# A change to a kernel

A Trainium2 kernel in raw Bass. Each change is traced through the code before it is run; then its result is given, and at the end why.

## The inputs

From the reference program:

~~~python
D_MODEL = 1024
BATCH = 1
SEQ = 512
DEPTH = 2
MEM_LEN = 256
N_MIXERS = 2
N_A = (DEPTH + N_MIXERS - 1) // N_MIXERS
N_B = DEPTH // N_MIXERS
ROPE_THETA = 10000.0
NORM_EPS = 1e-6
DA_HEADS = D_MODEL // 128
DA_QK_DIM = 64
DA_V_DIM = 2 * DA_QK_DIM
DA_Q_BLOCK = 128
DB_PAIRS = ((128, 1), (512, 4), (2048, 16))
DB_SLOTS = 8
DB_HEAD_DIM = 128
DB_Q_BLOCK = 64
XA_HEADS = 4
XA_HEAD_DIM = D_MODEL // XA_HEADS
D_FF = 4 * D_MODEL
kernel_name = 'hybrid_diff_dilated_encoder'
_drawn_inputs = setup_inputs
def setup_inputs(seed: int = 0) -> dict:
    key = jax.random.key(seed)
    ks = jax.random.split(key, 24)
    def gain(k, shape):
        return 1.0 + 0.05 * jax.random.normal(k, shape, jnp.float32)
    def weight(k, shape, fan_in):
        return jax.random.normal(k, shape, jnp.float32) * (fan_in ** -0.5)
    D = D_MODEL
    da_w = DA_HEADS * DA_V_DIM
    db_w = len(DB_PAIRS) * DB_SLOTS * DB_HEAD_DIM
    xa_w = XA_HEADS * XA_HEAD_DIM
    x = jax.random.normal(ks[0], (BATCH, SEQ, D), jnp.float32)
    mem = jax.random.normal(ks[1], (BATCH, MEM_LEN, D), jnp.float32)
    positions = (jnp.arange(SEQ, dtype=jnp.int32)[None, :]
                 + jax.random.randint(ks[2], (BATCH, 1), 0, 1024, dtype=jnp.int32))
    return {
        'x': x,
        'mem': mem,
        'positions': positions,
        'mix_pre_g': gain(ks[3], (DEPTH, D)),
        'mix_post_g': gain(ks[4], (DEPTH, D)),
        'da_w_qkv': weight(ks[5], (N_A, D, 3 * da_w), D),
        'da_lambda': 0.1 * jax.random.normal(ks[6], (N_A, 4, DA_QK_DIM), jnp.float32),
        'da_subln_g': gain(ks[7], (N_A, DA_V_DIM)),
        'da_w_o': weight(ks[8], (N_A, da_w, D), da_w),
        'db_w_qkv': weight(ks[9], (N_B, D, 3 * db_w), D),
        'db_w_o': weight(ks[10], (N_B, DB_SLOTS * DB_HEAD_DIM, D), DB_SLOTS * DB_HEAD_DIM),
        'xa_pre_g': gain(ks[11], (DEPTH, D)),
        'mem_g': gain(ks[12], (DEPTH, D)),
        'xa_wq': weight(ks[13], (DEPTH, D, xa_w), D),
        'xa_wkv': weight(ks[14], (DEPTH, D, 2 * xa_w), D),
        'xa_wo': weight(ks[15], (DEPTH, xa_w, D), xa_w),
        'xa_post_g': gain(ks[16], (DEPTH, D)),
        'ffn_pre_g': gain(ks[17], (DEPTH, D)),
        'w_up': weight(ks[18], (DEPTH, D, D_FF), D),
        'w_down': weight(ks[19], (DEPTH, D_FF, D), D_FF),
        'ffn_post_g': gain(ks[20], (DEPTH, D)),
    }
def setup_inputs(seed=0):
    import zlib
    import numpy as np
    out = dict(_drawn_inputs(seed))
    spreads = {}
    factors = {}
    for name, (base, spread) in spreads.items():
        noise = np.random.default_rng([zlib.crc32(name.encode()), seed]).standard_normal(out[name].shape)
        drawn = base * np.exp(spread * noise) if base else spread * noise
        out[name] = __import__('jax').numpy.asarray(drawn.astype(out[name].dtype))
    for name, factor in factors.items():
        out[name] = (out[name] * factor).astype(out[name].dtype)
    return out
~~~

## The kernel

This version passes the check below. Parts that the changes do not touch are left out, as marked.

~~~python
import math
from contextlib import ExitStack
import numpy as np
import concourse.bass as bass
from concourse import mybir
D = 1024
S = 512
MEM = 256
P = 128
KT = D // P
NB = 512
EPS = 1e-6
THETA = 10000.0
DA_HEADS, DA_DQ = 8, 64
LAMBDA_INIT = 0.8 - 0.6 * math.exp(-0.3 * 0)
GROUPS, DB_DH = 3, 128
HALF = 4
DIL = 4
RADIUS = 64
XA_HEADS, XA_DH = 4, 256
XB = XA_DH // P
# ... lines 22 to 35 left out
    parts, rest = [], 2 * math.pi
# ... lines 37 to 48 left out
UNITS, TOTAL_UNITS = numbered(
    ["qkv0", "o0", "kv0", "xq0", "xo0", "ff0", "qkv1a", "qkv1b", "o1", "kv1", "xq1", "xo1", "ff1"],
    [6, 2, 4, 2, 2, 4 * CHUNKS, 3 * GROUPS, 3 * GROUPS, 2, 4, 2, 2, 4 * CHUNKS])
SPLIT_NAMES = ["pre0", "o0", "mem0", "xpre0", "xo0", "fpre0", "ff0", "pre1", "o1", "mem1", "xpre1", "xo1",
               "fpre1", "ff1"]
SPLITS, _ = numbered(SPLIT_NAMES, [KT * CHUNKS if n.startswith("ff") else KT for n in SPLIT_NAMES])
STAGED_NAMES = [n for n in SPLIT_NAMES if n not in ("o0", "xo0", "o1", "xo1")]
STAGED, _ = numbered(STAGED_NAMES, [KT * CHUNKS if n.startswith("ff") else KT for n in STAGED_NAMES])
STAT_NAMES = ["pre0", "mem0", "mix0", "xpre0", "xa0", "fpre0", "ff0",
              "pre1", "mem1", "mix1", "xpre1", "xa1", "fpre1", "ff1"]
STATS, _ = numbered(STAT_NAMES, [1] * len(STAT_NAMES))
STAT_BEFORE = {"pre0": UNITS["qkv0"] + 1, "ff0": UNITS["qkv1a"], "pre1": UNITS["qkv1a"] + 1, "ff1": TOTAL_UNITS}
# ... lines 61 to 71 left out
POOLED = {n: 4 if n[:2] in ("mi", "xa", "ff") else KT for n in STAT_NAMES}
def summed(name, k=None):
    before = sum(POOLED[n] - 1 for n in STAT_NAMES[:STATS[name]])
# ... lines 75 to 77 left out
def banks_out(u, m, ii=0, nb=4):
    return ii * 4 + (4 * (u // 2) + (m + 1) * (4 // nb))
def residue(ap, r):
    return ap.rearrange("p (l r) -> p r l", r=DIL)[:, r]
def build(nc, x, mem, positions, gains, consts, lam, subln_g, da_w_qkv, da_w_o, db_w_qkv, db_w_o,
# ... lines 83 to 86 left out
    AX = mybir.AxisListType
    def tiles(w):
        return w.rearrange("(r a p) (n c) -> r n p a c", a=2, p=P, c=NB)
    with ExitStack() as ctx:
        def sb(name, shape, dt=f32, scope=ctx):
            return scope.enter_context(nc.sbuf_tensor(name, shape, dt))
        def sem(name):
            return ctx.enter_context(nc.semaphore(name))
        x_sb = sb("x_sb", [P, KT, S])
        y_sb = sb("y_sb", [P, KT, S])
        act_hi = sb("act_hi", [P, KT, S], f32r)
        act_lo = sb("act_lo", [P, KT, S], f32r)
# ... lines 99 to 105 left out
        stage = sb("stage", [P, 2, S])
        half = sb("half", [P, 2, S])
# ... lines 108 to 113 left out
        ones = sb("ones", [P, P])
        ident = sb("ident", [P, P])
        phase4 = sb("phase4", [P, DIL])
        eps = sb("eps", [P, 1])
        rstd_cols = sb("rstd_cols", [P, 2 * DIL])
        small = sb("small", [P, 2, 8])
# ... lines 120 to 132 left out
            v0 = sb("v0", [P, S // P, D], scope=scope)
# ... lines 134 to 136 left out
            v1 = sb("v1", [P, GROUPS, S // P, HALF * P], scope=scope)
        with ExitStack() as scope:
            xq = sb("xq", [P, KT, S], scope=scope)
            xk = sb("xk", [P, KT, MEM], scope=scope)
            xv = sb("xv", [P, MEM // P, D], scope=scope)
# ... lines 142 to 144 left out
            mem_sq = sb("mem_sq", [P, KT, MEM], scope=scope)
# ... lines 146 to 149 left out
        ps = ctx.enter_context(nc.psum_tensor("ps", [P, 8, NB], f32))
# ... lines 151 to 155 left out
        bank_out = [sem("bank_out0"), sem("bank_out1")]
        hi_ready = sem("hi_ready")
        lo_ready = sem("lo_ready")
# ... lines 159 to 168 left out
        rope_done = sem("rope_done")
        sub_sq = sem("sub_sq")
        sub_stat = sem("sub_stat")
        sub_ln = sem("sub_ln")
# ... lines 173 to 187 left out
        lam_sums = sem("lam_sums")
# ... lines 189 to 196 stand in the diff
                self.lag = 3 if narrow else 2
                self.n = heads * self.steps
                self.e, self.p = (el_sb, plT_sb) if wide else (ex_sb, pxT_sb) if narrow else (e_sb, pT_sb)
                self.scores = sem(name + "_scores")
                self.taken = sem(name + "_taken")
# ... lines 202 to 223 stand in the diff
            return gain[:, n, k:k + 1]
        def wait_added(engine, post, k):
            by_dve, count = additions(post, k)
            engine.wait_ge(x_ready_dve if by_dve else x_ready, count)
# ... lines 228 to 373 left out
        def _(act):
            def heads_of(g, ii=0):
                act.wait_ge(raw_loaded[g % 4], ii * 32 + 16 * (g // 4 + 1))
                if g >= 2:
                    v, j = divmod(g - 2, 4)
                    if j < 3:
                        act.wait_ge(pair_used, ii * 6 + (3 * v + j + 1))
                    else:
# ... lines 382 to 388 stand in the diff
                    if between:
                        between(j)
                for m in range(5):
                    if m == 0 and u + 1 < TOTAL_UNITS:
                        heads_of(4 * u + 4, ii)
                    if m == 0 and tables_of is not None:
# ... lines 395 to 405 stand in the diff
                    if squares_at is not None:
# ... lines 407 to 413 stand in the diff
                nc.scalar.activation(rstd[:, 0:width], ps[:, stat_bank(name), 0:width], ACT.Ln,
                                     bias=eps[:, 0:1], scale=1.0 / D).then_inc(ln_done, 1)
                act.wait_ge(ln_done, n + 1)
                nc.scalar.activation(rstd[:, 0:width], rstd[:, 0:width], ACT.Exp,
                                     scale=-0.5).then_inc(rstd_ready, 1)
# ... lines 419 to 438 left out
            def sines(layer):
# ... lines 440 to 442 left out
                nc.scalar.activation(sin_sb[:, 0, :], source[:, 2, :], ACT.Sin, scale=cst[:, s:s + 1]).then_inc(tables, 1)
# ... lines 444 to 451 stand in the diff
                            act.wait_ge(a.turned, t - a.lag)
                        exp(a, t)
                    if a.lag <= t < a.n + a.lag:
                        n = t - a.lag
                        act.wait_ge(a.turned, n + 1)
                        if n >= 2:
                            act.wait_ge(a.weighed, n - 1)
                        nc.scalar.activation(a.p[:, n % 2, 0:a.blocks * P], a.turned_all(n),
                                             ACT.Copy).then_inc(a.pT, 1)
                    for after, event in events:
                        h, off = divmod(t - after, a.steps)
                        if off == 0 and 1 <= h <= a.heads:
                            event(a, h - 1)
            def exp_diff(a, t):
                for c in range(2):
                    nc.scalar.activation(a.e[:, t % (a.lag + 1), c * S:(c + 1) * S], ps[:, a.score_bank(t) + c, :], ACT.Exp,
# ... lines 468 to 474 stand in the diff
                w = a.blocks * P
                nc.scalar.activation(a.e[:, t % 3, 0:w], a.e[:, t % 3, 0:w], ACT.Exp,
                                     bias=small[:, t % 2, 2:3], scale=-1.0,
                                     accum_out=small[:, t % 2, 4:5]).then_inc(a.exps, 1)
            def by_token(ap):
                return ap.rearrange("p (l r) -> p r l", r=DIL)
            def by_column(ap):
# ... lines 482 to 492 stand in the diff
                    if h == 0:
                        act.wait_ge(att_l[0].o_out, k + 1)
                        nc.scalar.activation(act_hi[:, k, :], y_sb[:, k, :], ACT.Copy).then_inc(hi_ready, 1)
                return event
            def diff_out(a, h):
# ... lines 498 to 510 stand in the diff
                                     scale=-0.5).then_inc(sub_rstd, 1)
            def diff_head(a, h):
                act.wait_ge(sub_y, h + 1)
                nc.scalar.activation(act_hi[:, h, :], y_sb[:, h, :], ACT.Copy).then_inc(hi_ready, 1)
# ... lines 515 to 521 stand in the diff
                renew("pre0", k, lambda k: act.wait_ge(x_loaded[k // 2], 16))
# ... lines 523 to 527 left out
            nc.scalar.activation(lam_w[:, 2:4], lam_w[:, 0:2], ACT.Exp).then_inc(lam_exp, 1)
            for n in range(1, 4):
                unit(u + n)
# ... lines 531 to 538 stand in the diff
                        u = UNITS["qkv1a" if h == 0 else "qkv1b"]
                        unit(u, lambda m: root("pre1") if m == 0 and h == 0 else None,
                             done=3 if h == 0 else 2)
# ... lines 542 to 545 left out
                        u += 2 * GROUPS
                        if h == 0:
# ... lines 548 to 558 stand in the diff
                    if j == 0:
                        act.wait_ge(mem_loaded, 16 * (layer + 1))
                        for k in range(KT):
                            nc.scalar.activation(mem_sq[:, k, :], mem_sb[:, k, :], ACT.Square).then_inc(sq_ready, 1)
# ... lines 563 to 571 left out
                for n in range(4):
                    def between(j, n=n):
                        renew(f"xpre{layer}", PLAN[4 * n + j][1], post_norm(3 * layer))
                    if n < 2:
                        copies(u + n, lambda m, n=n: xv[:, m, n * NB:(n + 1) * NB], nb=2, between=between)
                    else:
# ... lines 578 to 585 stand in the diff
                root(f"xa{layer}")
                boundary(f"fpre{layer}", 3 * layer + 1, UNITS[f"ff{layer}"])
# ... lines 588 to 620 left out
        def _(dve):
            steps = 0
            def step(ins):
# ... lines 624 to 626 left out
                dve.wait_ge(dve_step, steps)
            def rests_of(g, ii=0):
# ... lines 629 to 635 stand in the diff
                    if between:
                        between(j)
# ... lines 638 to 643 stand in the diff
                        rests_of(4 * u + 6, ii)
                    if bank and m < 4:
                        bank(m)
                    if between and m in (1, 3):
                        between(2 + m // 2)
# ... lines 649 to 663 left out
            def rest(name, k, dst_lo, hi, source):
                dve.wait_ge(hi_ready, SPLITS[name] + k + 1)
                nc.vector.tensor_tensor(dst_lo, source, hi.bitcast(f32), ALU.subtract).then_inc(lo_ready, 1)
# ... lines 667 to 750 left out
            def reduced_angles(layer):
# ... lines 752 to 754 left out
                nc.vector.tensor_scalar(r, angle, 3.1415925, -3.1415925, ALU.min, ALU.max).then_inc(angles, 1)
# ... lines 756 to 769 stand in the diff
                    if 1 <= t <= a.n:
                        probs(a, t - 1, mid)
                    for after, event in events:
# ... lines 773 to 784 stand in the diff
                w, b = a.blocks * P, a.score_bank(t)
                nc.vector.tensor_tensor_reduce(
                    out=a.e[:, t % 3, 0:w], in0=ps[:, b:b + 2, :].rearrange("p b c -> p (b c)")[:, 0:w],
                    in1=mask[:, t % DIL, :], scale=-DB_DH ** -0.5, scalar=3.0e38, op0=ALU.add, op1=ALU.min,
                    accum_out=small[:, t % 2, 2:3]).then_inc(a.taken, 1)
# ... lines 790 to 838 left out
            for n in range(4):
                dst = q0 if n < 2 else k0
                rope_banks(u + n, lambda m, dst=dst, n=n: dst[:, 4 * (n % 2) + m:4 * (n % 2) + m + 1, :],
# ... lines 842 to 864 stand in the diff
                        rest("o1", k, act_lo[:, k, :], act_hi[:, k, :], y_sb[:, k, :])
                return event
            for layer in range(2):
                if layer == 1:
                    for h in range(2):
# ... lines 870 to 878 left out
                        with dve.Fori(0, GROUPS - 1) as g:
# ... lines 880 to 892 stand in the diff
                    if j == 0:
                        dve.wait_ge(rstd_ready, STATS[f"mem{layer}"] + 1)
# ... lines 895 to 901 left out
                def planned(at):
                    i, k = PLAN[at]
                    renew(3 * layer, layer, "mix_post_g", i, f"xpre{layer}", layer, "xa_pre_g", k)
                for n in range(4):
# ... lines 906 to 911 stand in the diff
                            dve.wait_ge(rstd_ready, STATS[f"xpre{layer}"] + 1)
                        dve.wait_ge(bank_done, 4 * (u + n) + m + 1)
# ... lines 914 to 924 stand in the diff
                boundary(3 * layer + 1, layer, "xa_post_g", f"fpre{layer}", layer, "ffn_pre_g",
                         UNITS[f"ff{layer}"])
# ... lines 927 to 973 left out
                        post_normed(5, 1, "ffn_post_g", i)
# ... lines 975 to 987 stand in the diff
                        if early and k == 0:
                            pe.wait_ge(hi_ready, split + 1)
# ... lines 990 to 1019 left out
            def statistic(name, part=None, squares=sq):
                v, width = STAT_BEFORE[name], squares.shape[-1]
                bank = ps[:, stat_bank(name), 0:width]
                if part != 1:
                    if v >= 2:
                        pe.wait_ge(bank_out[v % 2], 4 * (v // 2))
                    pe.wait_ge(sq_summed, summed(name))
                    last = nc.tensor.matmul(bank, ones[:, :], squares[:, 0, :], start=True, stop=(part is None))
                if part == 1:
                    for k in range(4, KT):
                        pe.wait_ge(sq_ready, KT * STATS[name] + k + 1)
                        last = nc.tensor.matmul(bank, ones[:, :], squares[:, k, :], start=False, stop=(k == KT - 1))
                if part != 0:
                    last.then_inc(stat_done, 1)
            def sums_read(name):
                return lambda: pe.wait_ge(ln_done, STATS[name] + 1)
            def columns(v, n):
                pe.wait_ge(bank_out[v % 2], 4 * (v // 2))
                for j in range(2 * DIL):
                    tile = rstd[0:1, :]
                    tile = natural(tile, j) if j < DIL else residue(tile, j - DIL)
                    last = nc.tensor.matmul(ps[:, 4 * (v % 2) + 3, j:j + 1], tile, ones[0:1, 0:1],
# ... lines 1042 to 1055 stand in the diff
                            pe.wait_ge(a.pT, copied)
                        for b in range(a.blocks):
                            last = nc.tensor.transpose(a.turn_banks(n, b),
                                                       a.e[:, n % (a.lag + 1), b * P:(b + 1) * P], ident[:, :])
                        last.then_inc(a.turned, 1)
                    if a.lag < t <= a.n + a.lag:
                        n = t - a.lag - 1
                        pe.wait_ge(a.pT, n + 1)
                        if n % a.steps == 0:
                            o_free(n // a.steps)
                        weigh(n // a.steps, n % a.steps, n).then_inc(a.weighed, 1)
                    h, off = divmod(t - 4, a.steps)
                    if head_stat and off == 0 and 1 <= h <= a.heads:
                        head_stat(h - 1)
            def o_read(read):
                def o_free(h):
                    if h >= 2:
                        pe.wait_ge(read, h - 1)
                return o_free
            def p_of(a, n, b):
                return a.p[:, n % 2, b * P:(b + 1) * P]
            pe.wait_ge(constants, 4)
            u = UNITS["qkv0"]
            for n in range(4):
                if n == 1:
                    statistic("pre0")
                unit(u + n, act_hi, act_lo, SPLITS["pre0"], last_bank=sums_read("pre0") if n == 1 else None,
# ... lines 1083 to 1093 stand in the diff
                    last = nc.tensor.matmul(ps[:, 2 * (t % 2) + c, :], q0[r, h, s * P:(s + 1) * P], k0[r, h, :],
                                            start=True, stop=True)
# ... lines 1096 to 1133 stand in the diff
                                last = nc.tensor.matmul(ps[:, b + 1, (g - 1) * P:g * P], residue(q1[:, g, h, :], r),
                                                        residue(k1[:, g, h, :], r), start=True, stop=True)
                            return last
# ... lines 1137 to 1159 stand in the diff
                split = SPLITS[f"mem{layer}"]
                for n in range(2):
                    unit(u + n, mem_hi, mem_lo, split, tokens=natural, nb=2)
                for n in range(2, 4):
# ... lines 1164 to 1195 stand in the diff
                down = (ff_hi, ff_lo, SPLITS[f"ff{layer}"])
# ... lines 1197 to 1238 left out
~~~

## The check

Each version is built for the chip and then run in the instruction-level simulator with its race detector on. The run must end, and the outputs must be finite and agree with the reference within bounds. A version can fail by a data race, a semaphore race, a deadlock, NaN or inf, wrong values, a read of memory that it has not written, or a refusal by the build. The simulator fills memory that was never written with NaN and refuses most reads of bytes that still belong to an earlier tile.

## Change 1, to the kernel above

~~~diff
--- before.py
+++ after.py
@@ -189,8 +189,10 @@
         lam_exp = sem("lam_exp")
         out_done = sem("out_done")
         class Attention:
-            def __init__(self, name, heads, blocks, wide=False, narrow=False):
+            def __init__(self, name, heads, blocks, wide=False, narrow=False, first_bank=0):
                 self.heads, self.steps, self.blocks = heads, S // P, blocks
+                self.first_bank, self.turned_bank = first_bank, 4 - first_bank
+                self.narrow = narrow
                 self.wide = wide
                 self.single = wide
                 self.depth = 4 if narrow else 2
@@ -202,22 +204,30 @@
                 self.exps = sem(name + "_exps")
                 self.probs = sem(name + "_probs")
                 self.mid = sem(name + "_mid")
+                self.mids = 0
                 self.turned = sem(name + "_turned")
                 self.pT = sem(name + "_pT")
                 self.weighed = sem(name + "_weighed")
                 self.o_out = sem(name + "_o_out")
             def turn_banks(self, n, b):
                 if self.wide:
-                    return ps[:, 4 + b // 4, (b % 4) * P:(b % 4 + 1) * P]
-                return ps[:, 4 if self.single else 4 + n % 2, b * P:(b + 1) * P]
+                    return ps[:, self.turned_bank + b // 4, (b % 4) * P:(b % 4 + 1) * P]
+                return ps[:, self.turned_bank + n % 2, b * P:(b + 1) * P]
             def turned_all(self, n):
                 if self.wide:
-                    return ps[:, 4:6, :].rearrange("p b c -> p (b c)")[:, 0:self.blocks * P]
-                return ps[:, 4 if self.single else 4 + n % 2, 0:self.blocks * P]
+                    both = ps[:, self.turned_bank:self.turned_bank + 2, :]
+                    return both.rearrange("p b c -> p (b c)")[:, 0:self.blocks * P]
+                return ps[:, self.turned_bank + n % 2, 0:self.blocks * P]
             def score_bank(self, t):
-                return t % 4 if self.depth == 4 else 2 * (t % 2)
+                return self.first_bank + 2 * (t % 2)
+            def out_bank(self, h):
+                return self.turned_bank + 2 + h % 2
+            def narrow_scores(self, t):
+                return ps[:, t % 2, t // 2 % 2 * MEM:(t // 2 % 2 + 1) * MEM]
+            def cross_bank(self, k):
+                return (6 if k // XB % 2 else 2) + k % XB
         att_d = Attention("diff", DA_HEADS, S // P)
-        att_l = [Attention(f"dil{h}", HALF, S // P + 2, wide=True) for h in range(2)]
+        att_l = [Attention(f"dil{h}", HALF, S // P + 2, wide=True, first_bank=4 * (1 - h)) for h in range(2)]
         att_x = [Attention(f"cross{i}", XA_HEADS, MEM // P, narrow=True) for i in range(2)]
         def gcol(layer, name, k):
             n = layer * len(LAYER_GAINS) + LAYER_GAINS.index(name)
@@ -382,7 +392,7 @@
                         act.wait_ge(bank_done, ii * 8 + 4 * (v + 1))
                 nc.scalar.activation(w_hi[:, g % 2], raw[:, g % 4], ACT.Copy).then_inc(w_hi_ready, 1)
             def unit(u, bank=None, ii=0, nb=4, between=None, done=2,
-                     second=2, tables_of=None):
+                     second=2, tables_of=None, first_steps=None):
                 for j in range(2):
                     if 2 + j >= done:
                         heads_of(4 * u + 2 + j, ii)
@@ -395,11 +405,13 @@
                         sines(tables_of)
                     if m == second and u + 1 < TOTAL_UNITS:
                         heads_of(4 * u + 5, ii)
+                    if first_steps and m < first_steps[2]:
+                        attention(first_steps[0], first_steps[1], m)
                     if bank and m < nb:
                         bank(m)
                     if between and m in (1, 3):
                         between(2 + m // 2)
-            def copies(u, dst, nb=4, width=NB, scale=None, squares_at=None, between=None, second=2):
+            def copies(u, dst, nb=4, width=NB, scale=None, squares_at=None, between=None, second=2, first_steps=None):
                 def bank(m):
                     src = ps[:, 4 * (u % 2) + m, 0:width]
                     act.wait_ge(bank_done, 4 * u + (m + 1) * (4 // nb))
@@ -407,7 +419,7 @@
                         nc.scalar.activation(sq[:, squares_at + m, 0:width], src, ACT.Square).then_inc(sq_ready, 1)
                     nc.scalar.activation(dst(m), src, ACT.Copy, scale=scale(m) if scale else 1.0
                                          ).then_inc(bank_out[u % 2], 4 // nb)
-                unit(u, bank, nb=nb, between=between, second=second)
+                unit(u, bank, nb=nb, between=between, second=second, first_steps=first_steps)
             def root(name, width=S):
                 n = STATS[name]
                 act.wait_ge(stat_done, n + 1)
@@ -444,8 +456,8 @@
                 act.wait_ge(angles, 2 * layer + 2)
                 nc.scalar.activation(cos_sb[:, 0, :], source[:, 3, :], ACT.Sin).then_inc(tables, 1)
                 nc.scalar.preload_act_table_set("natural_log_exp_and_others")
-            def attention(a, exp, *events):
-                for t in range(a.n + max(e[0] for e in events) + 1):
+            def attention(a, exp, started, *events):
+                for t in range(started, a.n + max(e[0] for e in events) + 1 if events else started + 1):
                     if t < a.n:
                         act.wait_ge(a.taken, t + 1)
                         if t > a.lag:
@@ -468,7 +480,7 @@
                                          bias=small[:, t % 2, 2 + c:3 + c],
                                          accum_out=small[:, t % 2, 4 + c:5 + c]).then_inc(a.exps, 1)
             def exp_cross(a, t):
-                nc.scalar.activation(a.e[:, t % (a.lag + 1), 0:MEM], ps[:, a.score_bank(t), 0:MEM], ACT.Exp,
+                nc.scalar.activation(a.e[:, t % (a.lag + 1), 0:MEM], a.narrow_scores(t), ACT.Exp,
                                      bias=small[:, t % 2, 2:3],
                                      accum_out=small[:, t % 2, 4:5]).then_inc(a.exps, 1)
             def exp_dilated(a, t):
@@ -482,11 +494,11 @@
                 return ap.rearrange("p (r l) -> p r l", r=DIL)
             def dilated_to_y(a, h):
                 act.wait_ge(a.weighed, a.steps * (h + 1))
-                nc.scalar.activation(by_token(y_sb[:, h, :]), by_column(ps[:, 6 + h % 2, :]),
+                nc.scalar.activation(by_token(y_sb[:, h, :]), by_column(ps[:, a.out_bank(h), :]),
                                      ACT.Copy).then_inc(a.o_out, 1)
             def dilated_split(a, h):
                 act.wait_ge(a.weighed, a.steps * (h + 1))
-                nc.scalar.activation(by_token(act_hi[:, HALF + h, :]), by_column(ps[:, 6 + h % 2, :]),
+                nc.scalar.activation(by_token(act_hi[:, HALF + h, :]), by_column(ps[:, a.out_bank(h), :]),
                                      ACT.Copy).then_inc(hi_ready, 1)
             def first_half_split(k):
                 def event(a, h):
@@ -498,13 +510,13 @@
                 act.wait_ge(a.weighed, a.steps * (h + 1))
                 if h >= 2:
                     act.wait_ge(sub_stat, h - 1)
-                nc.scalar.activation(stage[:, h % 2, :], ps[:, 6 + h % 2, :], ACT.Square).then_inc(sub_sq, 1)
-                nc.scalar.activation(y_sb[:, h, :], ps[:, 6 + h % 2, :], ACT.Copy).then_inc(a.o_out, 1)
+                nc.scalar.activation(stage[:, h % 2, :], ps[:, att_d.out_bank(h), :], ACT.Square).then_inc(sub_sq, 1)
+                nc.scalar.activation(y_sb[:, h, :], ps[:, att_d.out_bank(h), :], ACT.Copy).then_inc(a.o_out, 1)
             def diff_root(a, h):
                 act.wait_ge(sub_stat, h + 1)
                 if h >= 2:
                     act.wait_ge(sub_y, h - 1)
-                nc.scalar.activation(half[:, h % 2, :], ps[:, 6 + h % 2, :], ACT.Ln, bias=eps[:, 0:1],
+                nc.scalar.activation(half[:, h % 2, :], ps[:, att_d.out_bank(h), :], ACT.Ln, bias=eps[:, 0:1],
                                      scale=1.0 / P).then_inc(sub_ln, 1)
                 act.wait_ge(sub_ln, h + 1)
                 nc.scalar.activation(half[:, h % 2, :], half[:, h % 2, :], ACT.Exp,
@@ -515,7 +527,7 @@
             def head_split(a, h):
                 act.wait_ge(a.weighed, a.steps * (h + 1))
                 for b in range(XB):
-                    nc.scalar.activation(act_hi[:, XB * h + b, :], ps[:, 6 + b, :], ACT.Copy).then_inc(hi_ready, 1)
+                    nc.scalar.activation(act_hi[:, XB * h + b, :], ps[:, a.cross_bank(XB * h + b), :], ACT.Copy).then_inc(hi_ready, 1)
             nc.scalar.preload_act_table_set("natural_log_exp_and_others")
             heads_of(0)
             for k in range(KT):
@@ -531,8 +543,8 @@
             copy_columns(u + 4, 1)
             for n in range(2):
                 copies(u + 4 + n, lambda m, n=n: v0[:, m, n * NB:(n + 1) * NB],
-                       scale=lambda m: rstd_cols[:, m:m + 1])
-            attention(att_d, exp_diff, (2, diff_out), (5, diff_root), (7, diff_head))
+                       scale=lambda m: rstd_cols[:, m:m + 1], first_steps=(att_d, exp_diff, 2) if n == 1 else None)
+            attention(att_d, exp_diff, 2, (2, diff_out), (5, diff_root), (7, diff_head))
             for layer in range(2):
                 if layer == 1:
                     for h in range(2):
@@ -548,11 +560,12 @@
                             copy_columns(u, 2)
                         for g in range(GROUPS):
                             copies(u + g, lambda m, g=g: v1[:, g, m, :],
-                                   scale=lambda m, g=g: rstd_cols[:, m + (DIL if g else 0):][:, 0:1])
+                                   scale=lambda m, g=g: rstd_cols[:, m + (DIL if g else 0):][:, 0:1],
+                                   first_steps=(att_l[h], exp_dilated, 2) if g == GROUPS - 1 else None)
                         if h == 0:
-                            attention(att_l[h], exp_dilated, (2, dilated_to_y))
+                            attention(att_l[h], exp_dilated, 2, (2, dilated_to_y))
                         else:
-                            attention(att_l[h], exp_dilated, (2, dilated_split),
+                            attention(att_l[h], exp_dilated, 2, (2, dilated_split),
                                       *[(k - 3, first_half_split(k)) for k in range(HALF)])
                 u = UNITS[f"o{layer}"]
                 def mem_squares(j):
@@ -578,8 +591,8 @@
                         copies(u + n, lambda m, n=n: xk[:, 4 * (n - 2) + m, :], width=MEM, between=between)
                 u = UNITS[f"xq{layer}"]
                 unit(u, lambda m: root(f"xpre{layer}") if m == 0 else None)
-                unit(u + 1)
-                attention(att_x[layer], exp_cross, (3, head_split))
+                unit(u + 1, first_steps=(att_x[layer], exp_cross, 3))
+                attention(att_x[layer], exp_cross, 3, (3, head_split))
                 u = UNITS[f"xo{layer}"]
                 for n in range(2):
                     copies(u + n, lambda m, n=n: y_sb[:, 4 * n + m, :], squares_at=4 * n, second=4 if n == 1 else 2)
@@ -629,7 +642,7 @@
                 dve.wait_ge(w_hi_ready, ii * 8 + (g + 1))
                 nc.vector.tensor_tensor(w_lo[:, g % 2], raw[:, g % 4], w_hi[:, g % 2].bitcast(f32),
                                         ALU.subtract).then_inc(w_lo_ready, 1)
-            def unit(u, bank=None, ii=0, between=None, done=2, ahead=2, second=2):
+            def unit(u, bank=None, ii=0, between=None, done=2, ahead=2, second=2, first_steps=None):
                 for j in range(2):
                     if 2 + j >= done:
                         rests_of(4 * u + 2 + j, ii)
@@ -638,6 +651,8 @@
                 for m in range(5):
                     if m == 0 and u + 1 < TOTAL_UNITS:
                         rests_of(4 * u + 4, ii)
+                    if m == 0 and first_steps:
+                        first_steps()
                     if m == second and u + 1 < TOTAL_UNITS:
                         rests_of(4 * u + 5, ii)
                     if m == 3 and ahead == 3:
@@ -756,14 +771,12 @@
                 dve.wait_ge(angles, 2 * layer + 1)
                 step(nc.vector.scalar_tensor_tensor(turns, r, -1.0, r, ALU.mult, ALU.max))
                 nc.vector.tensor_scalar(cosine, turns, -1.0, math.pi / 2, ALU.mult, ALU.add).then_inc(angles, 1)
-            def attention(a, take, probs, *events):
-                mids = 0
+            def attention(a, take, probs, steps, *events):
                 def mid(ins):
-                    nonlocal mids
-                    mids += 1
+                    a.mids += 1
                     ins.then_inc(a.mid, 1)
-                    dve.wait_ge(a.mid, mids)
-                for t in range(a.n + max([1] + [e[0] for e in events]) + 1):
+                    dve.wait_ge(a.mid, a.mids)
+                for t in steps:
                     if t < a.n:
                         dve.wait_ge(a.scores, t + 1)
                         take(a, t, mid)
@@ -773,12 +786,13 @@
                         h, off = divmod(t - after, a.steps)
                         if off == 0 and 1 <= h <= a.heads:
                             event(h - 1)
-            def take_max(width, count):
-                def take(a, t, mid):
-                    b = a.score_bank(t)
-                    nc.vector.tensor_reduce(small[:, t % 2, 2:2 + count], ps[:, b:b + count, 0:width], AX.X, ALU.max,
-                                            negate=True).then_inc(a.taken, 1)
-                return take
+            def take_max(a, t, mid):
+                if a.narrow:
+                    scores, count = a.narrow_scores(t), 1
+                else:
+                    scores, count = ps[:, a.score_bank(t):a.score_bank(t) + 2, :], 2
+                nc.vector.tensor_reduce(small[:, t % 2, 2:2 + count], scores, AX.X, ALU.max,
+                                        negate=True).then_inc(a.taken, 1)
             def take_masked(a, t, mid):
                 if t >= 3:
                     dve.wait_ge(a.turned, t - 2)
@@ -842,23 +856,23 @@
                            4 * n, DA_DQ // 2, scaling=scalings_at.get(n), done=3 if n else 2, ahead=3,
                            second=2 if n else 0, between=angles_between(0) if n == 0 else None)
             unit(u + 4, done=3)
-            unit(u + 5)
             dve.wait_ge(lam_exp, 1)
             step(nc.vector.tensor_tensor(lam_w[:, 4:5], lam_w[:, 3:4], lam_w[:, 2:3], ALU.subtract))
             step(nc.vector.tensor_scalar(lam_w[:, 5:6], lam_w[:, 4:5], -LAMBDA_INIT, None, ALU.add))
+            unit(u + 5, first_steps=lambda: attention(att_d, take_max, probs_diff, range(2)))
             def diff_scale(h):
                 dve.wait_ge(sub_rstd, h + 1)
                 nc.vector.scalar_tensor_tensor(y_sb[:, h, :], y_sb[:, h, :], subg[:, 1:2], half[:, h % 2, :],
                                                ALU.mult, ALU.mult).then_inc(sub_y, 1)
             def diff_rest(h):
                 rest("o0", h, act_lo[:, h, :], act_hi[:, h, :], y_sb[:, h, :])
-            attention(att_d, take_max(S, 2), probs_diff, (6, diff_scale), (8, diff_rest))
+            attention(att_d, take_max, probs_diff, range(2, att_d.n + 9), (6, diff_scale), (8, diff_rest))
             def by_token(ap):
                 return ap.rearrange("p (l r) -> p r l", r=DIL)
             def dilated_rest(h):
                 k = HALF + h
                 rest("o1", k, by_token(act_lo[:, k, :]), by_token(act_hi[:, k, :]),
-                     ps[:, 6 + h % 2, :].rearrange("p (r l) -> p r l", r=DIL))
+                     ps[:, att_l[1].out_bank(h), :].rearrange("p (r l) -> p r l", r=DIL))
             def first_half_rest(k):
                 def event(h):
                     if h == 0:
@@ -880,13 +894,16 @@
                             rope(1, bass.ds(g, 1), g)
                             rope(2, bass.ds(g + 1, 1), g)
                         rope(2 * GROUPS - 1, slice(GROUPS - 1, GROUPS), 0)
-                        for g in range(GROUPS):
-                            unit(u + 2 * GROUPS + g)
+                        a = att_l[h]
                         if h == 0:
                             dve.wait_ge(mask_step, MASK_STEPS)
-                            attention(att_l[h], take_masked, probs_plain)
+                        for g in range(GROUPS):
+                            unit(u + 2 * GROUPS + g, first_steps=None if g < GROUPS - 1 else
+                                 lambda: attention(a, take_masked, probs_plain, range(2)))
+                        if h == 0:
+                            attention(a, take_masked, probs_plain, range(2, a.n + 1))
                         else:
-                            attention(att_l[h], take_masked, probs_plain, (2, dilated_rest),
+                            attention(a, take_masked, probs_plain, range(2, a.n + 3), (2, dilated_rest),
                                       *[(k - 2, first_half_rest(k)) for k in range(HALF)])
                 u = UNITS[f"o{layer}"]
                 def mem_rests(j):
@@ -906,6 +923,7 @@
                     unit(u + n, between=lambda j, n=n: planned(4 * n + j))
                 planned(16)
                 u = UNITS[f"xq{layer}"]
+                a = att_x[layer]
                 for n in range(2):
                     def queries(m, n=n):
                         if n == 0 and m == 0:
@@ -914,11 +932,12 @@
                         nc.vector.scalar_tensor_tensor(xq[:, 4 * n + m, :], ps[:, 4 * ((u + n) % 2) + m, :],
                                                        XA_DH ** -0.5, rstd[:, :], ALU.mult, ALU.mult
                                                        ).then_inc(bank_out[(u + n) % 2], 1)
-                    unit(u + n, queries)
+                    unit(u + n, queries, first_steps=None if n == 0 else
+                         lambda: attention(a, take_max, probs_plain, range(3)))
                 def head_rests(h):
                     for k in range(XB * h, XB * (h + 1)):
-                        rest(f"xo{layer}", k, act_lo[:, k, :], act_hi[:, k, :], ps[:, 6 + k % XB, :])
-                attention(att_x[layer], take_max(MEM, 1), probs_plain, (3, head_rests))
+                        rest(f"xo{layer}", k, act_lo[:, k, :], act_hi[:, k, :], ps[:, a.cross_bank(k), :])
+                attention(a, take_max, probs_plain, range(3, a.n + 4), (3, head_rests))
                 for n in range(2):
                     unit(UNITS[f"xo{layer}"] + n)
                 dve.wait_ge(rstd_ready, STATS[f"xa{layer}"] + 1)
@@ -975,13 +994,15 @@
         @block.tensor
         def _(pe):
             def unit(u, hi, lo, split, ii=0, split_ii=0, tokens=None, nb=4, width=NB, last_bank=None, before=None,
-                     early=False):
+                     early=False, after_first=None):
                 s = 4 * (u % 2)
                 if u >= 2:
                     pe.wait_ge(bank_out[u % 2], ii * 4 + 4 * (u // 2))
                 for j in range(4):
                     if j == 3 and before:
                         before()
+                    if j == 1 and after_first:
+                        after_first()
                     pe.wait_ge(w_lo_ready, ii * 8 + (4 * u + j + 1))
                     for a in range(2):
                         k = 2 * j + a
@@ -1042,14 +1063,16 @@
                                             start=True, stop=True)
                 last.then_inc(cols_done, 1)
                 return lambda: pe.wait_ge(cols_read, n)
-            def attention(a, scores, scores_read, per_step, weigh, o_free, head_stat=None):
-                for t in range(a.n + a.lag + 3):
+            def attention(steps, a, scores, scores_read, per_step, weigh, o_free, banks_free, head_stat=None):
+                for t in steps:
                     if t < a.n:
                         if t >= a.depth:
                             pe.wait_ge(scores_read, per_step * (t - a.depth + 1))
                         scores(t // a.steps, t % a.steps, t).then_inc(a.scores, 1)
                     if a.lag <= t < a.n + a.lag:
                         n = t - a.lag
+                        if n == 0:
+                            banks_free()
                         pe.wait_ge(a.probs, n + 1)
                         copied = n if a.single else n - 1
                         if copied > 0:
@@ -1083,11 +1106,7 @@
                      early=(n == 0))
             pe.wait_ge(rstd_ready, STATS["pre0"] + 1)
             read = columns(u + 4, 1)
-            for n in range(2):
-                unit(u + 4 + n, act_hi, act_lo, SPLITS["pre0"], tokens=natural, last_bank=read if n == 0 else None)
-            pe.wait_ge(rope_done, 16)
-            for n in range(2):
-                pe.wait_ge(bank_out[(u + 4 + n) % 2], banks_out(u + 4 + n, 3))
+            unit(u + 4, act_hi, act_lo, SPLITS["pre0"], tokens=natural, last_bank=read)
             def scores_diff(h, s, t):
                 for c in range(2):
                     r = slice(c * DA_DQ, (c + 1) * DA_DQ)
@@ -1096,38 +1115,51 @@
                 return last
             def weigh_diff(h, s, n):
                 for b in range(S // P):
-                    last = nc.tensor.matmul(ps[:, 6 + h % 2, s * P:(s + 1) * P], v0[:, b, h * P:(h + 1) * P],
+                    last = nc.tensor.matmul(ps[:, att_d.out_bank(h), s * P:(s + 1) * P], v0[:, b, h * P:(h + 1) * P],
                                             p_of(att_d, n, b), start=(b == 0), stop=(b == S // P - 1))
                 return last
             def head_stat(h):
                 pe.wait_ge(sub_sq, h + 1)
                 pe.wait_ge(att_d.o_out, h + 1)
-                nc.tensor.matmul(ps[:, 6 + h % 2, :], ones[:, :], stage[:, h % 2, :], start=True,
+                nc.tensor.matmul(ps[:, att_d.out_bank(h), :], ones[:, :], stage[:, h % 2, :], start=True,
                                  stop=True).then_inc(sub_stat, 1)
-            attention(att_d, scores_diff, att_d.exps, 2, weigh_diff, o_read(sub_ln), head_stat)
-            pe.wait_ge(att_d.o_out, DA_HEADS)
+            def values_out():
+                last_v = UNITS["qkv0"] + 5
+                pe.wait_ge(bank_out[last_v % 2], banks_out(last_v, 3))
+            diff = (att_d, scores_diff, att_d.exps, 2, weigh_diff, o_read(sub_ln), values_out, head_stat)
+            def diff_starts():
+                pe.wait_ge(rope_done, 16)
+                pe.wait_ge(bank_out[(u + 4) % 2], banks_out(u + 4, 3))
+                attention(range(2), *diff)
+            unit(u + 5, act_hi, act_lo, SPLITS["pre0"], tokens=natural, before=diff_starts)
+            attention(range(2, att_d.n + 1), *diff)
+            pe.wait_ge(att_d.exps, 2 * att_d.n)
+            def mixer_ends():
+                attention(range(att_d.n + 1, att_d.n + 5), *diff)
             for layer in range(2):
                 if layer == 1:
                     split = SPLITS["pre1"]
                     for h in range(2):
                         u = UNITS["qkv1a" if h == 0 else "qkv1b"]
-                        unit(u, act_hi, act_lo, split, last_bank=sums_read("ff0") if h == 0 else None, early=(h == 0))
                         if h == 0:
+                            unit(u, act_hi, act_lo, split, last_bank=sums_read("ff0"), early=True)
                             statistic("pre1")
+                        else:
+                            unit(u, act_hi, act_lo, split, after_first=mixer_ends)
+                            pe.wait_ge(att_l[0].o_out, HALF)
                         with pe.Fori(0, GROUPS - 1) as g:
                             unit(u + 1, act_hi, act_lo, split, g, last_bank=sums_read("pre1"))
                             unit(u + 2, act_hi, act_lo, split, g)
                         unit(u + 2 * GROUPS - 1, act_hi, act_lo, split)
                         read = columns(u + 2 * GROUPS, 2) if h == 0 else None
-                        for g in range(GROUPS):
-                            unit(u + 2 * GROUPS + g, act_hi, act_lo, split, tokens=natural if g == 0 else residue,
+                        u += 2 * GROUPS
+                        for g in range(GROUPS - 1):
+                            unit(u + g, act_hi, act_lo, split, tokens=natural if g == 0 else residue,
                                  last_bank=read if g == 0 else None)
-                        pe.wait_ge(rope_done, 16 + 8 * GROUPS * (h + 1))
-                        for g in range(GROUPS):
-                            v = u + 2 * GROUPS + g
-                            pe.wait_ge(bank_out[v % 2], banks_out(v, 3))
+                        last_v = u + GROUPS - 1
+                        a = att_l[h]
                         def scores_dilated(h, r, t):
-                            b = 2 * (t % 2)
+                            b = a.score_bank(t)
                             nc.tensor.matmul(ps[:, b, :], residue(q1[:, 0, h, :], r), k1[:, 0, h, :],
                                              start=True, stop=True)
                             for g in (1, 2):
@@ -1137,23 +1169,28 @@
                         def weigh_dilated(h, r, n):
                             for b in range(S // P + 2):
                                 g, tile = (0, b) if b < S // P else (b - S // P + 1, r)
-                                last = nc.tensor.matmul(ps[:, 6 + h % 2, r * P:(r + 1) * P],
-                                                        v1[:, g, tile, h * P:(h + 1) * P], p_of(att_l[0], n, b),
+                                last = nc.tensor.matmul(ps[:, a.out_bank(h), r * P:(r + 1) * P],
+                                                        v1[:, g, tile, h * P:(h + 1) * P], p_of(a, n, b),
                                                         start=(b == 0), stop=(b == S // P + 1))
                             return last
-                        if h == 0:
-                            attention(att_l[h], scores_dilated, att_l[h].taken, 1, weigh_dilated, o_read(att_l[h].o_out))
-                            pe.wait_ge(att_l[h].o_out, HALF)
-                        else:
-                            def o_split(head):
-                                if head >= 2:
-                                    pe.wait_ge(lo_ready, SPLITS["o1"] + HALF + head - 1)
-                            attention(att_l[h], scores_dilated, att_l[h].taken, 1, weigh_dilated, o_split)
+                        def o_split(head):
+                            if head >= 2:
+                                pe.wait_ge(lo_ready, SPLITS["o1"] + HALF + head - 1)
+                        def values_out():
+                            pe.wait_ge(bank_out[last_v % 2], banks_out(last_v, 3))
+                        dilated = (a, scores_dilated, a.taken, 1, weigh_dilated,
+                                   o_read(a.o_out) if h == 0 else o_split, values_out)
+                        def dilated_starts():
+                            pe.wait_ge(rope_done, 16 + 8 * GROUPS * (h + 1))
+                            pe.wait_ge(bank_out[(last_v - 1) % 2], banks_out(last_v - 1, 3))
+                            attention(range(2), *dilated)
+                        unit(last_v, act_hi, act_lo, split, tokens=residue, before=dilated_starts)
+                        attention(range(2, a.n + 1), *dilated)
+                        pe.wait_ge(a.taken, a.n)
+                        mixer_ends = lambda dilated=dilated: attention(range(a.n + 1, a.n + 5), *dilated)
                 o = UNITS[f"o{layer}"]
                 split = SPLITS[f"o{layer}"]
-                if layer == 0:
-                    pe.wait_ge(sub_ln, DA_HEADS)
-                unit(o, act_hi, act_lo, split, before=lambda: statistic(f"mem{layer}", squares=mem_sq))
+                unit(o, act_hi, act_lo, split, after_first=mixer_ends, before=lambda: statistic(f"mem{layer}", squares=mem_sq))
                 unit(o + 1, act_hi, act_lo, split, last_bank=sums_read(f"mem{layer}"), before=lambda: statistic(f"mix{layer}", 0))
                 statistic(f"mix{layer}", 1)
                 u = UNITS[f"kv{layer}"]
@@ -1164,32 +1201,41 @@
                     unit(u + n, mem_hi, mem_lo, split, width=MEM, last_bank=sums_read(f"mix{layer}"))
                 u = UNITS[f"xq{layer}"]
                 unit(u, act_hi, act_lo, SPLITS[f"xpre{layer}"], before=lambda: statistic(f"xpre{layer}"))
-                unit(u + 1, act_hi, act_lo, SPLITS[f"xpre{layer}"], last_bank=sums_read(f"xpre{layer}"))
-                for n in range(4):
-                    v = UNITS[f"kv{layer}"] + n
-                    pe.wait_ge(bank_out[v % 2], banks_out(v, 3))
                 def scores_cross(h, s, t):
                     v, m = divmod(XB * h + XB - 1, 4)
                     pe.wait_ge(bank_out[(u + v) % 2], banks_out(u + v, m))
                     for b in range(XB):
-                        last = nc.tensor.matmul(ps[:, a.score_bank(t), 0:MEM], xq[:, XB * h + b, s * P:(s + 1) * P],
+                        last = nc.tensor.matmul(a.narrow_scores(t), xq[:, XB * h + b, s * P:(s + 1) * P],
                                                 xk[:, XB * h + b, :], start=(b == 0), stop=(b == XB - 1))
                     return last
                 def weigh_cross(h, s, n):
                     for d in range(XB):
                         for b in range(MEM // P):
                             c = (XB * h + d) * P
-                            last = nc.tensor.matmul(ps[:, 6 + d, s * P:(s + 1) * P], xv[:, b, c:c + P], p_of(a, n, b),
+                            last = nc.tensor.matmul(ps[:, a.cross_bank(XB * h + d), s * P:(s + 1) * P], xv[:, b, c:c + P], p_of(a, n, b),
                                                     start=(b == 0), stop=(b == MEM // P - 1))
                     return last
                 def split_read(h):
-                    if h >= 1:
-                        pe.wait_ge(lo_ready, SPLITS[f"xo{layer}"] + XB * h)
+                    if h >= 2:
+                        pe.wait_ge(lo_ready, SPLITS[f"xo{layer}"] + XB * (h - 1))
+                def queries_out():
+                    pe.wait_ge(bank_out[(u + 1) % 2], banks_out(u + 1, 3))
                 a = att_x[layer]
-                attention(a, scores_cross, a.exps, 1, weigh_cross, split_read)
-                u = UNITS[f"xo{layer}"]
-                unit(u, act_hi, act_lo, SPLITS[f"xo{layer}"])
-                unit(u + 1, act_hi, act_lo, SPLITS[f"xo{layer}"], before=lambda: statistic(f"xa{layer}", 0))
+                cross = (a, scores_cross, a.exps, 1, weigh_cross, split_read, queries_out)
+                def cross_starts():
+                    for n in range(4):
+                        v = UNITS[f"kv{layer}"] + n
+                        pe.wait_ge(bank_out[v % 2], banks_out(v, 3))
+                    attention(range(3), *cross)
+                unit(u + 1, act_hi, act_lo, SPLITS[f"xpre{layer}"], last_bank=sums_read(f"xpre{layer}"),
+                     before=cross_starts)
+                attention(range(3, a.n + 1), *cross)
+                xo = UNITS[f"xo{layer}"]
+                pe.wait_ge(a.exps, a.n)
+                pe.wait_ge(lo_ready, SPLITS[f"xo{layer}"] + XB * (XA_HEADS - 1))
+                unit(xo, act_hi, act_lo, SPLITS[f"xo{layer}"],
+                     after_first=lambda: attention(range(a.n + 1, a.n + 6), *cross))
+                unit(xo + 1, act_hi, act_lo, SPLITS[f"xo{layer}"], before=lambda: statistic(f"xa{layer}", 0))
                 statistic(f"xa{layer}", 1)
                 u = UNITS[f"ff{layer}"]
                 up = (act_hi, act_lo, SPLITS[f"fpre{layer}"])
~~~

### Trace

1. Hunks in order.
- `Attention`: `first_bank`, `turned_bank`, persistent `mids`; new `out_bank`, `narrow_scores`, `cross_bank`. `att_l[0]` scores in banks 4–7, turns in 0–1, outputs in 2–3; `att_l[1]` and `att_d` score in 0–3, turn in 4–5, output in 6–7.
- ACT: `first_steps` runs early exps inside the last projection unit; `attention` takes `started`; bank names change.
- DVE: `first_steps` at m == 0, `steps` ranges, lambda arithmetic moved up, `take_max` rewritten, mask wait moved up.
- PE: `after_first` at j == 1; early scores in `before` at j == 3; tails run inside the next unit; waits on `o_out`, `sub_ln`, `rope_done` and `bank_out` moved or removed.
- Cross attention: scores at `ps[:, t % 2, t // 2 % 2 * MEM:...]`, outputs in banks 2–3 and 6–7.

2. Diff start. Unit 4 uses banks 0–3 and unit 5 banks 4–7. `diff_starts` waits `rope_done` 16 and unit 4's `bank_out`, then writes scores t=0 to banks 0–1 and t=1 to 2–3. Could the engines wait in a ring? ACT at m=0 does `heads_of(24)`, which needs pair j=2 of unit 5, used by PE before j == 3. DVE does `rests_of(24)` and then waits `scores` 1 and 2. ACT's `heads_of(25)` needs `bank_done` 24, and PE reaches it because w_lo 24 came from DVE's opening loop. The start advances.

3. Diff middle and tail. n=32, lag=2. At t=2, `banks_free` waits unit 5's copies before the transpose into bank 4. `range(2, 33)` ends with transpose 30 and weigh 29. `range(33, 37)` does transpose 31, weigh 30 and 31, and `head_stat(7)` at t=36. Unit 6 writes banks 0–3 after `pe.wait_ge(att_d.exps, 64)`, so scores 30 and 31 have been read. Its first pair needs heads 0 and 1 only.

4. Removed `sub_ln` wait. Does unit 6's `statistic("mem0")` overwrite head 7's sum before the Ln reads it? The `stat_bank` definition is left out; if it is bank 7, the paths coincide. PE at j=2 needs the third w_lo of unit 6. Its w_hi, `heads_of(26)`, comes in ACT's unit 6, after `diff_root(7)` and its `act.wait_ge(sub_ln, h + 1)`. The Ln is therefore complete before j == 3.

5. Moved lambda lines. `lam_w[:, 5:6]` is now computed before DVE's unit 5 runs `probs_diff` for step 0, and `lam_exp` is incremented by ACT before its unit 1. `a.mids` persists across the split calls, so `mid` waits keep counting upward.

6. Dilated, h=0. `4 * CHUNKS` is a multiple of four, so qkv1a starts even; u + 8 is even (banks 0–3) and u + 7 odd (4–7). Early scores use 4–7 after unit u + 7 is out. n=16: the main range ends with transpose 14 and weigh 13; the tail does transpose 15 and weigh 14 and 15 inside qkv1b's first unit, which is odd and writes 4–7. `a.taken` 16 shows those scores read. The tail uses banks 0–3; the next unit follows `att_l[0].o_out` 4.

7. Dilated, h=1. The last value unit is odd, so scores use 0–3, turns 4–5 and outputs 6–7. Does h=0's tail see a rebound `a`? `after_first=mixer_ends` runs before `a = att_l[h]`, and o1's tail runs before `a = att_x[layer]`. The tuples hold the earlier functions, and both tails run before `a` is rebound, so the rebinding is harmless. For mem1's statistic, DVE's `rests_of(4 * u + 2)` follows `dilated_rest(3)`, and PE's j=2 waits for it; the DVE read of bank 7 precedes the statistic.

8. Scoped buffers. Could `mem_hi` overwrite `v0` while the tail still weighs? ACT's `diff_out(7)` waits `weighed` 32 before `mem_squares` and the later `mem_hi` writes issue, so those reads are over. The mask builder and some scope lines are left out.

9. Cross output banks. Head 0 writes banks 2–3 at t=4, after the t=4 score wait covers query bank m=3 of unit xq, so those banks are empty. Heads 2 and 3 wait `lo_ready` 2 and 4. Unit xo writes 0–3 after `exps` 16 and `lo_ready` 6, which covers head 2. Head 2 is weighed by t=15, so this wait is reachable. The tail covers transposes 14–15 and weighs 13–15. Unit xo's j=3 waits for head 3's rests before xo+1 uses banks 6–7. These counts hold.

10. Cross start, deadlock. DVE's first three steps need `exps` 1 and 2, which ACT gives at m=0 and m=1. Before its third exp ACT waits `bank_done` 4·(u+1) in `heads_of`; PE can finish unit xq+1 without DVE's remaining steps. No cycle appears.

11. Cross score banks. `self.depth` stays 4, and PE waits only when `t >= a.depth`. By hand: t=0 is bank 0 columns 0–255; t=1 bank 1 columns 0–255; t=2 bank 0 columns 256–511; t=3 bank 1 columns 256–511; t=4 bank 0 columns 0–255. The old form was `t % 4`, four separate banks. What orders PE's write of t=2 after the reads of t=0? `attention(range(3), *cross)` issues t=0, 1 and 2 together. The wait in `scores_cross` for t=2 is the same `bank_out` value as for t=0, since both are head 0. After `scores` 1, DVE's `take_max` may read bank 0 columns 0–255, and then ACT's exp reads them, while PE writes columns 256–511 of bank 0. No line waits `taken` or `exps` in between.

12. Later trips. At t=4 PE waits `exps` 1, freeing the old left half, but scores t=2 in the right half may be under exp. At t=6 it waits `exps` 3, and `pT` 2, waited for at t=5, comes after ACT's exp of t=4, so t=4 is closed. The bytes are disjoint, so the data are not overwritten, and `start=True` clears only bits of finished groups. Yet the Trainium skill's PSUM page says TensorE writing while ScalarE or VectorE reads the same bank and quadrant is a collision even at disjoint columns, with wrong data read. All 128 partitions are used by both sides, so every quadrant meets.

13. Other new bank uses. Diff and dilated scores occupy whole separate banks with depth 2, and turns wait for `pT`; ACT and DVE reads pass through `taken` or `hi_ready`. The shared cross score bank is the only unordered pair found.

14. Weighing. The counts for tails, waits and deadlock close. The remaining fault is layer 0's cross attention: scores t=2 written into bank 0 while scores t=0 are read there. It fails as a PSUM bank conflict if the detector judges by bank; a check by bytes alone would let it pass. The forecast is a race on that bank.

Verdict before the run: it fails with a data race (chance of passing: 36 in 100).

### Result

The version failed with a data race.

~~~text
PsumBankConflict: PSUM bank conflict (core 0): DVE READ(ps) and the earlier PE WRITE(ps) both use PSUM bank 0, partitions 0-31, and nothing orders them: the earlier instruction is PE instruction #1574 and engine DVE is only synchronized with PE instructions through #1570.
Prior Instruction I-8677 :  PE Matmult out=[dt.float32@ps_set+256:[[4096, 128], [1, 256]]] in=[dt.float32@xk_set+256:[[2048, 128], [1, 256]], dt.float32@xq_set+768:[[4096, 128], [1, 128]]] start_tensor_calc=False stop_tensor_calc=True tile_size=(128, 128) tile_position=(0, 0)  update:S[cross0_scores]++1
Current Instruction I-4710 : DVE TensorReduce wait:S[cross0_scores]>=1 out=[dt.float32@small_set+2:[[16, 128], [1, 1]]] in=[dt.float32@ps_set:[[4096, 128], [1, 256]]] op=AluOpType.max axis=AxisListType.X negate=True  update:S[cross0_taken]++1
~~~

## Trying a fix

Step 11 names it: I-8677, PE's write of score 2 (`ps_set+256`), shares bank 0 with DVE's I-4710 read of score 0; PE must wait for `exps`, so depth becomes 2. Separately, `started` 2 skips `first_half_split(0)`, whose offset -3 falls at t=1; offset `k - 2` restores it.

~~~diff
--- before.py
+++ after.py
@@ -196,5 +196,5 @@
                 self.wide = wide
                 self.single = wide
-                self.depth = 4 if narrow else 2
+                self.depth = 2
                 self.lag = 3 if narrow else 2
                 self.n = heads * self.steps
@@ -567,5 +567,5 @@
                         else:
                             attention(att_l[h], exp_dilated, 2, (2, dilated_split),
-                                      *[(k - 3, first_half_split(k)) for k in range(HALF)])
+                                      *[(k - 2, first_half_split(k)) for k in range(HALF)])
                 u = UNITS[f"o{layer}"]
                 def mem_squares(j):
~~~

PE now waits `exps` 1 before score 2; ACT's exp follows DVE's `taken`, so both reads are over. The early start adds a wait, but ACT supplies that exp at m=0, before its `bank_done` wait, so no ring forms. The first-half splits fall at t=2 to 5, after the last value unit and before `dilated_split` at t=6, keeping the `hi_ready` order. Layer 1 has not been seen running; left-out bank uses remain the risk. Chance of passing: 80 in 100.

The patched version passed the check.

The run confirms that the patched version passes in the simulator; it was not run on a chip. The patch cures the conflict: PE enters a score bank only after the exp of two steps earlier. It gives up scores running up to four steps ahead, and the third early score now waits, so the two halves in `narrow_scores` no longer buy anything. Neither hunk was tested alone, so the need for `k - 2` rests on the code.

## Why change 1 failed

The deciding rule, in the message and the Trainium skill's PSUM page, is bank and quadrant, not bytes. That page measured collisions on trn2 at disjoint columns with wrong data read, so a chip run of the failing version is exposed too (not run). Before the change `t % 4` gave four separate banks, so depth 4 was safe. The second rule: an event of a split step loop runs only if its step lies in a call that carries it.

The trace in hindsight. The forecast was right. Step 11 decided it. The result settles the doubt in step 14: the checker judges by bank.

Step 14 is false in "The counts for tails, waits and deadlock close". It is also false in calling layer 0's cross attention the remaining fault: the lost split described next is a second one, and layer 1's cross attention issues its scores by the same lines. In the dilated h=1 ACT call, the split of k=0 is due at t=1. The early call takes t=0 and 1 without events, and the later one starts at 2, so that split and its `hi_ready` increment are lost. A later stall is likely (not run). The patched version has `k - 2`, so it lacks this fault. Step 7 never tested these events.

To carry over. When blocks that one engine writes and another reads share a PSUM bank and a quadrant, check that the wait depth counts banks, not blocks. When a step loop is split, check that every event's step lies in a call that carries the events.
